# A change to a kernel

A Trainium2 kernel in raw Bass. Each change is traced through the code before it is run; then its result is given, and at the end why.

## The inputs

From the reference program:

~~~python
D_MODEL = 1024
BATCH = 1
SEQ = 512
DEPTH = 1
GRID_W = 64
CTX_LEN = 256
N_BRANCH = 4
MIX_WIDTH = D_MODEL // N_BRANCH
POOL_WINDOWS = (2, 4, 8, 16)
POOL_GROUPS = len(POOL_WINDOWS)
FNET_GROUPS = 4
HYENA_ORDER = 2
HYENA_BANDS = 16
HYENA_POS_DIM = 1 + 2 * HYENA_BANDS
HYENA_FILTER_HIDDEN = 64
HYENA_DECAY_TARGET = 1e-2
HYENA_FAST_DECAY = 0.3
HYENA_SLOW_DECAY = 1.5
HYENA_DECAY_SHIFT = 0.05
SHORT_CONV = 3
NA_HEAD_DIM = 64
NA_HEADS = MIX_WIDTH // NA_HEAD_DIM
NA_WIN_H = 8
NA_WIN_W = 16
FFN_HIDDEN = 2816
EPS = 1e-6
NEG_INF = -1e30
POOL_OFF = 0
FNET_OFF = POOL_OFF + MIX_WIDTH
HYENA_OFF = FNET_OFF + MIX_WIDTH
NA_OFF = HYENA_OFF + 3 * MIX_WIDTH
GATE_OFF = NA_OFF + 3 * MIX_WIDTH
IN_WIDTH = GATE_OFF + N_BRANCH * D_MODEL
N_MIXERS = 2
N_META = 16
FOX_HEADS = 16
FOX_HEAD_DIM = D_MODEL // FOX_HEADS
FOX_Q_BLOCK = 128
HGRN_EXPAND = 128
HGRN_HEADS = D_MODEL // HGRN_EXPAND
HGRN_DK = HGRN_EXPAND
HGRN_DV = D_MODEL // HGRN_HEADS
HGRN_CHUNK = 64
def setup_inputs(seed=0):
    out = dict(first_inputs(seed))
    for name, value in second_inputs(seed + 1).items():
        if name != "x":
            out[name + "_2"] = value
    return out
def setup_inputs(seed=0):
    import zlib
    import numpy as np
    out = dict(_drawn_inputs(seed))
    spreads = {}
    factors = {'ctx': 3.453,
     'b_mod': 4.329,
     'norm1_g': 8.0,
     'norm2_g': 7.646,
     'pool_scale': 8.0,
     'hyena_conv_b': 8.0,
     'hyena_filt_w1': 5.405,
     'hyena_filt_b1': 8.0,
     'hyena_filt_w2': 5.805,
     'hyena_filt_b2': 8.0,
     'hyena_filt_w3': 5.415,
     'hyena_filt_b3': 8.0,
     'hyena_freq': 8.0,
     'na_rpb': 8.0,
     'ffn_conv_b': 8.0,
     'attn_norm_2': 8.0,
     'ffn_norm_2': 3.906,
     'final_norm_2': 2.888,
     'fox_q_norm_2': 8.0,
     'fox_k_norm_2': 8.0}
    for name, (base, spread) in spreads.items():
        noise = np.random.default_rng([zlib.crc32(name.encode()), seed]).standard_normal(out[name].shape)
        drawn = base * np.exp(spread * noise) if base else spread * noise
        out[name] = jnp.asarray(drawn.astype(out[name].dtype))
    for name, factor in factors.items():
        out[name] = (out[name] * factor).astype(out[name].dtype)
    return out
~~~

## The kernel

This version passes the check below. Parts that the changes do not touch are left out, as marked.

~~~python
import math
import numpy as np
import concourse.bass as bass
from concourse import mybir
from concourse.alu_op_type import AluOpType as ALU
F32 = mybir.dt.float32
F32R = mybir.dt.float32r
ACT = mybir.ActivationFunctionType
AX = mybir.AxisListType
L = 512
NT = 528
D = 1024
EPS = 1e-6
PHASES = []
NPE = [0]
TWO_PI = 2.0 * math.pi
C1 = 6.28125
C2 = 0.0019350051879882812
C3 = TWO_PI - C1 - C2
MAGIC = 12582912.0
VEC = [("b_mod", 48), ("norm1_g", 8), ("norm2_g", 8), ("pool_scale", 2), ("conv_w", 18), ("conv_b", 6),
       ("skip", 4), ("fconv_w", 66), ("fconv_b", 22), ("final_g", 8), ("attn_g", 8), ("ffn_g", 8),
       ("final2_g", 8), ("cc", 16), ("q_g", 1), ("k_g", 1), ("f_b1", 1), ("f_b2", 1), ("f_freq", 1),
       ("fox_b", 1)]
VOFF = {}
NV = 0
# ... lines 27 to 30 left out
    def __init__(self, fn, waits, sem, amount):
        self.fn, self.waits, self.sem, self.amount = fn, waits, sem, amount
        self.used = False
        self.value = 0
class Queue:
    def __init__(self, sem):
        self.sem, self.items, self.last = sem, [], None
    def put(self, fn, after=(), chain=True, sem=None, amount=1):
        waits = [t for t in after if t is not None]
        if chain and self.last is not None:
            waits.append(self.last)
        for t in waits:
            t.used = True
        tok = Tok(fn, waits, sem or self.sem, amount)
        self.items.append(tok)
        self.last = tok
        return tok
    def count(self, totals):
        for t in self.items:
            if t.used or t.amount == 16:
                totals[id(t.sem)] = totals.get(id(t.sem), 0) + t.amount
                t.value = totals[id(t.sem)]
# ... lines 53 to 65 left out
def build(nc, A, out):
    U8 = 1024
    base = (nc.sbuf_base + 31) // 32 * 32
    def sbt(name, shape, dt, off):
        return nc.alloc_sbuf_tensor_at(name, shape, dt, offset=base + off)
    PS = nc.alloc_psum_tensor("PS", [128, 4096], F32)
    def bank(b, n=512, p0=0, p1=128, off=0):
        return PS[p0:p1, b * 512 + off:b * 512 + off + n]
    def sem(name):
        return nc.alloc_semaphore(name)
    PE, V, S, G, SP = (Queue(sem(n)) for n in ("s_pe", "s_dve", "s_act", "s_pool", "s_sp"))
    def mm(o, l, r, start, stop, after=()):
        NPE[0] += 2 if l.dtype == F32 else 1
        return PE.put(lambda e: e.matmul(o, l, r, start=start, stop=stop), after, chain=False)
    def tr(o, i, ident, after=()):
        NPE[0] += 1
        return PE.put(lambda e: e.transpose(o, i, ident), after, chain=False)
    def act(o, i, f, after=(), bias=None, scale=1.0, accum=None):
        kw = {} if bias is None else {"bias": bias}
        if accum is not None:
            kw["accum_out"] = accum
        return S.put(lambda e: e.activation(o, i, f, scale=scale, **kw), after)
    def tt(o, a, b, op, after=(), q=None):
        return (q or V).put(lambda e: e.tensor_tensor(o, a, b, op), after)
    def ts(o, a, s1, s2, op0, op1=None, after=(), q=None):
        if op1 is None:
            return (q or V).put(lambda e: e.tensor_scalar(o, a, s1, None, op0), after)
        return (q or V).put(lambda e: e.tensor_scalar(o, a, s1, s2, op0, op1), after)
    def stt(o, a, s, b, op0, op1, after=()):
        return V.put(lambda e: e.scalar_tensor_tensor(o, a, s, b, op0, op1), after)
    def cp(o, a, after=(), q=None):
        return (q or V).put(lambda e: e.tensor_copy(o, a), after)
    def rcp(o, a, after=()):
        return V.put(lambda e: e.reciprocal(o, a), after)
    def rmax(o, a, after=(), negate=False):
        return V.put(lambda e: e.tensor_reduce(o, a, AX.X, ALU.max, negate=negate), after)
    def memset(q, o, v, after=()):
        return q.put(lambda e: e.memset(o, v), after)
    nload = [0]
    def load(dst, src, after=(), q=None):
        nload[0] += 1
        s = sem(f"ld{nload[0]}")
        return (q or SP).put(lambda e: e.dma_start(dst, src), after, chain=False, sem=s, amount=16)
    VT = sbt("VT", [128, NV], F32, 0)
    ID = sbt("ID", [128, 128], F32, 1024 + 128)
    ONE = sbt("ONE", [128, 128], F32, 1664)
    MASK = sbt("MASK", [128, 128], F32, 2176)
    MODT = sbt("MODT", [128, 96], F32, 2688)
    SM = sbt("SM", [128, 256], F32, 3072)
    CACT = sbt("CACT", [128, 16], F32, 4096)
    CTMP = sbt("CTMP", [128, 16], F32, 4160)
    RST = sbt("RST", [128, 528], F32, 4224)
    FIX = 6400
    assert NV * 4 <= 1152
    WS = sbt("WS", [128, 3, 2048], F32, FIX)
    WH = sbt("WH", [128, 2, 2048], F32R, FIX + 24 * U8)
    WL = sbt("WL", [128, 2, 2048], F32R, FIX + 40 * U8)
    XO = FIX + 56 * U8
    XH = sbt("XH", [128, 8, NT], F32R, XO)
    XL = sbt("XL", [128, 8, NT], F32R, XO + 16896)
    SQ = sbt("SQ", [128, 8, NT], F32, XO + 16896)
    ZO = XO + 33792
    HH = sbt("HH", [128, 22, L], F32R, ZO)
    HL = sbt("HL", [128, 22, L], F32R, ZO + 45056)
    X = sbt("X", [128, 8, L], F32, ZO + 90112)
    TO = ZO + 90112 + 16384
    T = [sbt(f"T{i}", [128, L], F32, TO + 2048 * i) for i in range(3)]
    assert base + TO + 3 * 2048 <= nc.sbuf_usable_end, (base + TO + 6144, nc.sbuf_usable_end)
    def vec(name, i=0, p0=0, p1=128):
        c = VOFF[name] + i
        return VT[p0:p1, c:c + 1]
# ... lines 137 to 152 left out
    def cols(w, c, n, raw=False, k0=0, k1=8):
        chunks.append((raw, k1 - k0, n, [(0, w[:, k0:k1, c:c + n])]))
# ... lines 155 to 184 left out
    class Stream:
        def __init__(self):
            self.at = -1
            self.loaded = 0
            self.split = 0
            self.landed = {}
            self.left = {}
            self.conv = {}
            self.nconv = 0
            self.done = {}
            self.place = {}
            self.hold = False
            self.at_done = False
        def resume(self):
            self.hold = False
            self.done[self.nconv - 1] = self.done[self.nconv - 2] = PE.last
            self.at_done = True
# ... lines 202 to 231 left out
        def next(self):
            if self.at >= 0:
                if self.at_done:
                    self.at_done = False
                elif self.at in self.conv:
                    self.done[self.conv[self.at][2]] = PE.last
                elif self.at not in self.left:
                    self.left[self.at] = [PE.last]
            self.at += 1
            j = self.at
            self.loads()
            self.convert(j)
            if j + 1 in self.landed and not self.hold:
                self.convert(j + 1)
            self.loads()
            raw, nk, n, parts = chunks[j]
            if raw:
                v = WS[:, j % 3, 0:nk * n].rearrange("p (k n) -> p k n", k=nk)
                return v, None, self.landed[j]
            s = self.place[j]
            vh = WH[:, s, 0:nk * n].rearrange("p (k n) -> p k n", k=nk)
            vl = WL[:, s, 0:nk * n].rearrange("p (k n) -> p k n", k=nk)
            return vh, vl, [self.conv[j][0], self.conv[j][1]]
    W = Stream()
    free = {b: [] for b in range(8)}
    t_rst = [None]
    ring = [0]
    def take(b):
        r = free[b]
        free[b] = []
        return r
    def nextbank(banks=(0, 1, 2)):
        ring[0] += 1
        return banks[ring[0] % len(banks)]
    def prod(o, terms, after=(), first=True, last=True):
        n = len(terms)
        for i, (lh, ll, rh, rl) in enumerate(terms):
            t = mm(o, lh, rh, first and i == 0, False, after if i == 0 else ())
            t = mm(o, lh, rl, False, False)
            t = mm(o, ll, rh, False, last and i == n - 1)
        return t
    def prod32(o, terms, after=()):
        n = len(terms)
        for i, (l, r) in enumerate(terms):
            t = mm(o, l, r, i == 0, i == n - 1, after if i == 0 else ())
        return t
    def split(hi, lo, full, after=()):
        h = act(hi, full, ACT.Copy, after=after)
        l = tt(lo, full, hi.bitcast(F32), ALU.subtract, after=[h, *after])
        return [h, l]
    class Stats:
        def __init__(self, n, tiles=T):
            self.tiles = tiles
            self.n, self.k, self.free = n, 0, [None, None]
            self.blocks = [(x, min(128, n - x)) for x in range(0, n, 128)]
            self.started = False
        def to_banks(self, tile, t, last):
            fr = [] if self.started else [b for i in range(len(self.blocks)) for b in take(3 + i)]
            for i, (x, w) in enumerate(self.blocks):
                u = mm(bank(3 + i, 1, p1=w), tile[:, x:x + w], ONE[:, 0:1], not self.started, last,
                       [t, t_one, *fr] if i == 0 else ())
            self.started = True
            return u
        def add(self, src, after, direct=False):
            k, n, acc = self.k, self.n, self.tiles[2]
            self.k += 1
            if k == 0:
                self.acc = act(acc[:, 0:n], src, ACT.Square, after=[*after, *t_t, V.last])
                return
            sq = self.tiles[k % 2][:, 0:n]
            s = act(sq, src, ACT.Square, after=[*after, *t_t, self.free[k % 2], *([V.last] if k < 3 else [])])
            if direct:
                self.free[k % 2] = self.to_banks(sq, s, False)
            else:
                self.acc = self.free[k % 2] = tt(acc[:, 0:n], acc[:, 0:n], sq, ALU.add, after=[s, self.acc])
        def end(self, stat):
            blocks = self.blocks
            nb, w = len(blocks), blocks[0][1]
# ... lines 310 to 323 left out
    t_t = []
    def rms_stats(after, src, n, stat, direct=()):
        st = Stats(n)
        for k in range(8):
            st.add(src(k), after[k], k in direct)
        return st.end(stat)
    def rms_apply(st, src, n, c0, scales, shifts, dst, sq, ready=(), full=False):
        b, t = st
        rinv = b if isinstance(b, bass.AP) else bank(b, n)
# ... lines 333 to 357 left out
    def prodk(outs, terms_of, after, ready_k):
        for k in range(8):
            for x, o in enumerate(outs):
                lh, ll, rh, rl = terms_of[x][k]
                w = [*after, *ready_k[k]] if x == 0 else ()
                mm(o, lh, rh, k == 0, False, w)
                mm(o, lh, rl, False, False)
                t = mm(o, ll, rh, False, k == 7)
        return t
# ... lines 367 to 369 left out
    MROW = [sbt(f"MROW{i}", [2, 256], F32, ZO + (110 + i) * U8) for i in range(2)]
    def mark(name):
        PHASES.append((name, NPE[0]))
# ... lines 373 to 375 left out
    CA = CACT[:, :].rearrange("p (j k) -> p j k", j=2)
    MT = MODT[:, :].rearrange("p (m j) -> p m j", j=2)
    MODB = 7
    t_mod = {}
    def modchunk(i):
        w, _, ready = W.next()
        b = MODB - i % 2
        fr = take(b)
# ... lines 384 to 388 left out
        def rest():
            for m in range(2):
                t = mm(bank(b, 2, off=256 + 2 * m), mrow[:, 128 * m:128 * m + 128], ID[0:2, 0:2], True, True,
                       [row, t_id])
            t_mrow[i % 2] = [t]
            for m in range(2):
                mb = 2 * i + m
                v = ts(MODT[:, 2 * mb:2 * mb + 2], bank(b, 2, off=256 + 2 * m), vec("b_mod", mb), None, ALU.add,
                       after=[t, t_vec])
                t_mod[mb] = v
            free[b] = [v]
        return rest
    MACC = sbt("MACC", [128, 256], F32, ZO + 111 * U8)
    MSRC = sbt("MSRC", [128, 2, 4, 256], F32, ZO + 64 * U8)
    l_ms = [None, None]
    def mload(i, h, after):
        src = A["w_mod"][512 * h:512 * h + 512, 256 * i:256 * i + 256].rearrange("(k p) n -> p k n", p=128)
        l_ms[h] = load(MSRC[:, h, :, :], src, [after], G)
# ... lines 407 to 416 left out
        def rest():
            fr = take(MODB)
            for m in range(2):
                t = mm(bank(MODB, 1, off=m), MACC[:, 128 * m:128 * m + 128], ONE[:, 0:1], True, True, [v, *fr])
            t_macc[:] = [t]
            o = MODT[:, 4 * i:4 * i + 4].rearrange("p (m j) -> p m j", j=2)[:, :, 0]
            u = tt(o, bank(MODB, 2), VT[:, 2 * i:2 * i + 2], ALU.add, after=[t])
            free[MODB] = [u]
            t_mod[2 * i] = t_mod[2 * i + 1] = u
        return rest
    mark("hyena filters")
    def zone(name, shape, dt, k):
        return sbt(name, shape, dt, ZO + int(k * U8))
    KR = zone("KR", [128, 4, L], F32, 0)
    KI = zone("KI", [128, 4, L], F32, 8)
    FC = zone("FC", [128, 4, 1024], F32, 16)
    FH = zone("FH", [128, 4, 2, L], F32, 32)
    FP = zone("FP", [128, 4, L], F32, 48)
    FM = zone("FM", [128, 4, L], F32, 56)
    FD = zone("FD", [128, 4, 256], F32, 64)
    FW3 = zone("FW3", [65, 1024], F32, 68)
    FT = zone("FT", [33, L], F32, 72)
    FW1 = zone("FW1", [33, 64], F32, 74)
    FW2 = zone("FW2", [64, 64], F32, 74.25)
    FA = zone("FA", [64, L], F32, 75)
    FK = zone("FK", [64, L], F32, 77)
    FS1 = zone("FS1", [65, L], F32, 79)
    FAB = zone("FAB", [128, 2, L], F32, 81)
    FN = zone("FN", [128, 2, 256], F32, 85)
# ... lines 446 to 455 left out
    def sine(o, pre, bname, after, busy=()):
        a = ts(FA[:, :], pre, vec(bname, 0, 0, 64), vec("f_freq", 0, 0, 64), ALU.add, ALU.mult,
               after=[*after, *busy, t_vec])
        ts(FK[:, :], FA[:, :], 1.0 / TWO_PI, MAGIC, ALU.mult, ALU.add)
        ts(FK[:, :], FK[:, :], -MAGIC, None, ALU.add)
        for c in (C1, C2, C3):
            stt(FA[:, :], FK[:, :], -c, FA[:, :], ALU.mult, ALU.add)
        c = ts(FA[:, :], FA[:, :], 3.1415925, -3.1415925, ALU.min, ALU.max)
        s = act(o, FA[:, :], ACT.Sin, after=[c])
        return a, s
# ... lines 466 to 473 left out
    free[3] = free[4] = [s2]
# ... lines 475 to 478 left out
    ST = SM[:, 240:252]
# ... lines 480 to 516 left out
        free[absb[o]] = [c]
    mark("modulation of the first norm")
    CTX = zone("CTX", [128, 8, 256], F32, 16)
# ... lines 520 to 524 left out
    def scal(col):
        return lambda k: SM[:, col + k:col + k + 1]
    def vecs(name):
        return lambda k: vec(name, k)
    def modcol(part, j=0):
        return lambda k: MT[:, 8 * part + k, j:j + 1]
    def xdst(c0, n):
        return lambda k: (XH[:, k, c0:c0 + n], XL[:, k, c0:c0 + n])
    xn = rms_apply(xst, xk, L, 0, scal(A1), modcol(0), xdst(0, L), SQ, [t_a1])
    FNF = FN[:, :, :].rearrange("p o c -> p (o c)")
    for j in range(4):
        for kind, (src, dst) in enumerate(((FP, KR), (FM, KI))):
# ... lines 537 to 544 left out
    HCH = zone("HCH", [128, 8, 256], F32R, 24)
    HCL = zone("HCL", [128, 8, 256], F32R, 32)
    SQC = zone("SQC", [128, 8, 256], F32, 72)
    def terms(w, wl, c, n=128, tok=(0, L), XX=(XH, XL), nk=8, k0=0):
        return [(w[:, k, c:c + n], wl[:, k, c:c + n], XX[0][:, k0 + k, tok[0]:tok[1]],
                 XX[1][:, k0 + k, tok[0]:tok[1]]) for k in range(nk)]
    def terms_t(w, wl, tok, XX=(XH, XL)):
        return [(XX[0][:, k, tok[0]:tok[1]], XX[1][:, k, tok[0]:tok[1]], w[:, k, :], wl[:, k, :])
                for k in range(8)]
    def flat(x):
        return [t for y in x for t in y]
    mark("projections")
    YH = zone("YH", [128, 8, L], F32R, 72)
    YL = zone("YL", [128, 8, L], F32R, 88)
    PU = zone("PU", [128, 2, NT], F32, 47.75)
    FU = zone("FU", [128, 2, L], F32, 43.75)
    HV = zone("HV", [128, 6, L], F32, 52)
    Q1 = zone("Q1", [128, 2, L], F32, 64)
    K1 = zone("K1", [128, 2, L], F32, 68)
    V1 = zone("V1", [128, 4, 256], F32, 20)
    KC = zone("KC", [128, 2, 256], F32, 16)
    VC = zone("VC", [128, 2, 256], F32, 18)
    m1 = memset(G, PU[:, :, 0:8], 0.0, [t_filter, t_fpe])
    m2 = memset(G, PU[:, :, 520:528], 0.0)
    def conv3(dst, src, w, bias, after):
        a = act(dst, src, ACT.Identity, after=after, bias=bias, scale=w[1])
        stt(dst[:, 1:L], src[:, 0:L - 1], w[0], dst[:, 1:L], ALU.mult, ALU.add, [a])
        return stt(dst[:, 0:L - 1], src[:, 1:L], w[2], dst[:, 0:L - 1], ALU.mult, ALU.add)
    CLS = zone("CLS", [128, 4, 1024], F32, 88)
    CC = zone("CC", [128, 256], F32, 110.25)
    AB = zone("AB", [128, 4, 2, 256], F32, 80)
    l_cls = load(CLS[:, :, :], A["four_l"].rearrange("(k p) n -> p k n", p=128), [*flat(xn), V.last, S.last], G)
    l_cc = load(CC[:, :], A["four_c"], [*flat(xn), V.last, S.last], G)
    CNT = zone("CNT", [128, 2, L], F32, 72)
    PW = zone("PW", [128, 2, 128], F32, 111.25)
# ... lines 580 to 583 left out
    PR = zone("PR", [128, 2, L], F32, 106.125)
    def windows(part):
        if part == 0:
            for m in range(2):
                tt(P2[:, m, 1:528], PU[:, m, 0:527], PU[:, m, 1:528], ALU.add,
                   [pj["pool", 0], pj["pool", 1], m2, *flat(cn), PE.last])
            for m in range(2):
                tt(P4[:, m, 2:527], P2[:, m, 1:526], P2[:, m, 3:528], ALU.add)
            return tt(P8[:, 4:525], P4[:, 1, 2:523], P4[:, 1, 6:527], ALU.add)
        tt(PR[64:128, 1, :], P8[64:128, 4:516], P8[64:128, 12:524], ALU.add)
        cp(PR[0:64, 0, :], P2[0:64, 0, 8:520])
        cp(PR[64:128, 0, :], P4[64:128, 0, 8:520])
        cp(PR[0:64, 1, :], P8[0:64, 8:520])
        tt(CNT[:, :, :], PR[:, :, :], CNT[:, :, :], ALU.mult, [l_cnt])
        return tt(CNT[:, :, :], CNT[:, :, :], PU[:, :, 8:520], ALU.subtract)
    pj = {}
    for i in range(8):
        w, wl, ready = W.next()
        if i < 7:
            if i == 0:
                bb = [nextbank(), nextbank()]
                tf = prodk([bank(b) for b in bb], [terms(w, wl, 128 * m) for m in range(2)],
                           [*ready, *take(bb[0]), *take(bb[1])], xn)
            for m in range(2):
                if i == 0:
                    b, t = bb[m], tf
                else:
                    b = nextbank()
                    t = prod(bank(b), terms(w, wl, 128 * m), [*ready, *flat(xn), *take(b)])
                if i == 0:
                    pj["pool", m] = v = cp(PU[:, m, 8:520], bank(b), [t, m2])
                elif i == 1:
                    pj["fnet", m] = v = act(FU[:, m, :], bank(b), ACT.Copy, [t])
                elif i < 5:
                    c = 2 * (i - 2) + m
                    pj["hy", c] = v = conv3(HV[:, c, :], bank(b), [vec("conv_w", 6 * x + c) for x in range(3)],
                                            vec("conv_b", c), [t, t_fpe])
                elif i == 5:
                    pj["q", m] = v = act(Q1[:, m, :], bank(b), ACT.Copy, [t], scale=0.125)
                else:
                    pj["k", m] = v = act(K1[:, m, :], bank(b), ACT.Copy, [t])
                free[b] = [v]
            if i == 6:
                for m in range(2):
                    b = nextbank()
                    t = prod(bank(b, 256), terms(w, wl, 128 * m, tok=(0, 256), XX=(HCH, HCL)),
                             [*ready, *flat(cn), *take(b)])
                    pj["kc", m] = v = act(KC[:, m, :], bank(b, 256), ACT.Copy, [t])
                    free[b] = [v]
        else:
            for c in range(4):
                b = nextbank()
                t = prod(bank(b, 256), terms_t(w, wl, (128 * c, 128 * c + 128)), [*ready, *take(b)])
                pj["v", c] = v = act(V1[:, c, :], bank(b, 256), ACT.Copy, [t])
                free[b] = [v]
            for c in range(2):
                b = nextbank()
                t = prod(bank(b, 256), terms_t(w, wl, (128 * c, 128 * c + 128), XX=(HCH, HCL)), [*take(b)])
                pj["vc", c] = v = act(VC[:, c, :], bank(b, 256), ACT.Copy, [t])
                free[b] = [v]
        if i == 0:
# ... lines 645 to 647 left out
        if i == 2:
            cn = rms_apply(cstat.end(ST), lambda k: CTX[:, k, :], 256, 0, scal(AC), modcol(0, 1),
                           lambda k: (HCH[:, k, :], HCL[:, k, :]), SQC, [t_a1, t_fpe])
            l_cnt = load(CNT[:, :, :], A["inv_cnt"], flat(cn), G)
        if i in (5, 6):
            t_win = windows(i - 5)
    t_pe_proj = PE.last
    DM = zone("DM", [128, 4, 1024], F32, 24)
    l_dm = load(DM[:, :, :], A["dct4"].rearrange("(k p) n -> p k n", p=128), [t_pe_proj], G)
    def half(m):
        return 64 * (m % 2), 64 * (m % 2) + 64
    mark("fourier mixer")
    ab = {}
    for tb in range(4):
        b = nextbank()
        fr = take(b)
        for fb in range(2):
            t = mm(bank(b, 256, off=256 * fb), FU[:, fb, 128 * tb:128 * tb + 128], CC[:, :], True, True,
                   [l_cc, pj["fnet", 0], pj["fnet", 1], *fr])
        ab[tb] = v = cp(AB[:, tb, :, :].rearrange("p f n -> p (f n)"), bank(b), [t, pj["fnet", 1]])
        free[b] = [v]
    ysplit = {}
    for fb in range(2):
        b = nextbank()
        t = prod32(bank(b), [(AB[:, tb, fb, 128 * x:128 * x + 128], CLS[:, tb, 512 * x:512 * x + 512])
                             for tb in range(4) for x in range(2)], [l_cls, ab[3], *take(b)])
        v = cp(T[0][:, :], bank(b), [t])
        free[b] = [v]
        ysplit["f", fb] = [T, v, t]
        if fb == 0:
            a0 = v
            cpx = cp(T[1][:, :], T[0][:, :], [v])
        else:
            t_fn = t
    split(YH[:, 2, :], YL[:, 2, :], T[1][:, :], [cpx, t_fn])
    t_fs = split(YH[:, 3, :], YL[:, 3, :], T[0][:, :], [v, t_fn])
    mark("pooling mixer")
    for m in range(2):
        b = nextbank()
        t = mm(bank(b), PW[:, m, :], CNT[:, m, :], True, True, [t_win, l_pw, *take(b)])
        c = act(T[m][:, :], bank(b), ACT.Copy, [t, *t_fs], scale=vec("pool_scale", m))
        free[b] = [c]
        t_ps = split(YH[:, m, :], YL[:, m, :], T[m][:, :], [c, t_fn])
    mark("hyena mixer")
    ZT = zone("ZT", [128, 4, 256], F32, 43.75)
    ZS = zone("ZS", [128, 4, L], F32, 80)
    YP = zone("YP", [128, 4, L], F32, 96)
# ... lines 695 to 697 left out
    for n in range(2):
# ... lines 699 to 708 left out
        for j in range(4):
# ... lines 710 to 717 left out
            zc, zs = ZS[:, j, 0:256], ZS[:, j, 256:512]
            kc, ks = KR[:, j, 256 * n:256 * n + 256], KI[:, j, 256 * n:256 * n + 256]
            tp = T[2][:, 0:256]
            tt(YP[:, j, 0:256], zc, kc, ALU.mult, [a])
            tt(tp, zs, ks, ALU.mult)
            tt(YP[:, j, 0:256], YP[:, j, 0:256], tp, ALU.subtract)
            tt(YP[:, j, 256:512], zc, ks, ALU.mult)
            tt(tp, zs, kc, ALU.mult)
            t_yp = tt(YP[:, j, 256:512], YP[:, j, 256:512], tp, ALU.add)
        for cb in range(2):
            b = nextbank((5, 6))
            t = prod32(bank(b), [(YP[:, j, 256 * x + 128 * cb:256 * x + 128 * cb + 128],
                                  DM[:, j, 512 * x:512 * x + 512]) for j in range(4) for x in range(2)],
                       [t_yp, *take(b)])
            v = stt(Z1[:, cb, :] if n == 0 else T[cb][:, :], zsrc[:, cb, :], vec("skip", 2 * n + cb), bank(b),
                    ALU.mult, ALU.add, [t, t_ps[0]])
# ... lines 734 to 739 left out
        zsrc = Z1[:, :, :]
    t_hpe = t
    for cb in range(2):
        t_hs = split(YH[:, 4 + cb, :], YL[:, 4 + cb, :], T[cb][:, :], [v, t_hpe])
    mark("neighbourhood attention")
    TR = zone("TR", [64, 60, 64], F32, 0)
    BM = zone("BM", [128, 4, 896], F32, 24)
    BAND = zone("BAND", [128, 64], F32, 38)
    JJ = zone("JJ", [64, 2, 128], F32, 38.5)
    NTP = [zone(f"NTP{i}", [128, 768], F32, 52 + 3 * i) for i in range(3)]
    NPT = [zone(f"NPT{i}", [128, 6, 128], F32, 40 + 3 * i) for i in range(2)]
    AT = zone("AT", [128, 4, 4], F32, 49)
    l_tr = load(TR[:, :, :], A["rpb_rows"], [t_yp], G)
    l_bd = load(BAND[:, :], A["band"], [t_hpe], G)
    l_jj = load(JJ[:, :, :], A["flip"], [t_hpe], G)
    t_bm = None
    for h in range(4):
        for c in range(2):
            b = nextbank()
            s0 = 1 + 7 * c
            fr = take(b)
            for x in range(2):
                t = mm(bank(b, 448), JJ[:, x, :],
                       TR[:, 15 * h + s0 - x:15 * h + s0 - x + 7, :].rearrange("p a k -> p (a k)"),
                       x == 0, x == 1, [l_tr, l_jj, *fr])
            t_bm = tt(BM[:, h, 448 * c:448 * c + 448].rearrange("p (s k) -> p s k", k=64),
                      bank(b, 448).rearrange("p (s k) -> p s k", k=64),
                      BAND[:, :].unsqueeze(1).broadcast_to([128, 7, 64]), ALU.add, [t, l_bd])
            free[b] = [t_bm]
    def attention(units, scores, soften, chunks_of, pt, values, finish):
        done = {}
        def part_c(n):
            values(n, done[n])
            finish(n)
        sc = {0: scores(0)}
        pr = {0: soften(0, sc[0])}
        for n in range(units):
            if n + 1 < units:
                sc[n + 1] = scores(n + 1)
            done[n] = pt(n, pr[n])
            if n >= 1:
                part_c(n - 1)
            if n + 1 < units:
                pr[n + 1] = soften(n + 1, sc[n + 1])
        part_c(units - 1)
    def softmax(tile, w, stat, extra, after):
        m = rmax(stat[:, 0:1], tile[:, 0:w], after, negate=True)
        e = act(tile[:, 0:w], tile[:, 0:w], ACT.Exp, [m], bias=stat[:, 0:1], accum=stat[:, 1:2])
        rcp(stat[:, 2:3], stat[:, 1:2], [e])
        return ts(tile[:, 0:w], tile[:, 0:w], stat[:, 2:3], None, ALU.mult)
    pe_tr = {}
    pv_last = {}
    def na_scores(n):
        h, i = n // 4, n % 4
        b = (0, 4)[n % 2]
        a0, a1 = half(h)
        q = Q1[a0:a1, h // 2, 128 * i:128 * i + 128]
        fr = [*take(b), *take(b + 1), pj["q", h // 2], pj["k", h // 2], pj["kc", h // 2]]
        mm(bank(b), q, K1[a0:a1, h // 2, :], True, True, fr)
        return mm(bank(b + 1, 256), q, KC[a0:a1, h // 2, :], True, True)
    def na_soften(n, t):
        h, i = n // 4, n % 4
        b = (0, 4)[n % 2]
        tile = NTP[n % 3]
        old = pe_tr.get(n - 3)
        s0 = 64 * (6 - 2 * i)
        v = tt(tile[:, 0:512], bank(b), BM[:, h, s0:s0 + 512], ALU.add, [t, t_bm, old, t_hs[0]])
        c = cp(tile[:, 512:768], bank(b + 1, 256))
        free[b] = [c]
        free[b + 1] = [c]
        return softmax(tile, 768, AT[:, n % 4, :], None, [])
    def na_pt(n, p):
        fr = [*take(2), *take(3), p]
        for c in range(6):
            t = tr(PS[:, 1024 + 128 * c:1152 + 128 * c], NTP[n % 3][:, 128 * c:128 * c + 128], ID[:, :], fr)
        pe_tr[n] = t
        s = act(NPT[n % 2][:, :, :].rearrange("p c q -> p (c q)"), PS[:, 1024:1792], ACT.Copy,
                [t, pv_last.get(n - 2)])
        free[2] = free[3] = [s]
        return s
    def na_values(n, ready):
        h, i = n // 4, n % 4
        a0, a1 = half(h)
        b = 6 + h // 2
        fr = [ready, *take(b), *[pj["v", c] for c in range(4)], pj["vc", 1]]
        for c in range(6):
            v = V1[:, c, 64 * h:64 * h + 64] if c < 4 else VC[:, c - 4, 64 * h:64 * h + 64]
            t = mm(PS[a0:a1, 512 * b + 128 * i:512 * b + 128 * i + 128], v, NPT[n % 2][:, c, :], c == 0, c == 5,
                   fr if c == 0 else ())
        pv_last[n] = t
    def na_finish(n):
        if n % 8 != 7:
            return
        m = n // 8
        c = act(T[m][:, :], bank(6 + m), ACT.Copy, [pv_last[n], *t_hs])
        free[6 + m] = [c]
        split(YH[:, 6 + m, :], YL[:, 6 + m, :], T[m][:, :], [c])
    attention(16, na_scores, na_soften, None, na_pt, na_values, na_finish)
    t_y = [S.last, V.last]
    t_na_pe = PE.last
    mark("gates and branches")
    GT = [zone("GT0", [128, 8, L], F32, 0), zone("GT1", [128, 8, L], F32, 48)]
    MGH = zone("MGH", [128, 8, L], F32R, 16)
    MGL = zone("MGL", [128, 8, L], F32R, 32)
    gt_free = [[t_na_pe, *t_y], [t_na_pe, *t_y]]
    mg = []
    later = []
    for h in range(2):
        mload(8, h, t_na_pe)
    META = sbt("META", [128, 8, 16], F32, ZO + 110 * U8 + 256)
    l_meta = load(META[:, :, :], A["metaT"].rearrange("(k p) n -> p k n", p=128), [t_na_pe], G)
    allb = (0, 1, 2)
    for dd in range(4):
        g = GT[dd % 2]
        tg = {}
        for b4 in range(4):
            w, wl, ready = W.next()
            for m in range(2):
# ... lines 858 to 861 left out
                if later:
                    later.pop()()
            later.append(modchunk_v(8 + 4 * dd + b4))
        w, wl, ready = W.next()
        for m in range(2):
# ... lines 867 to 883 left out
    MSQ = [sbt(f"MSQ{i}", [128, 16], F32, ZO + 112 * U8 + 64 * i) for i in range(3)]
    MRMS = sbt("MRMS", [128, 16], F32, ZO + 112 * U8 + 192)
# ... lines 886 to 890 left out
    st = Stats(L)
    for i in range(4):
        w, wl, ready = W.next()
# ... lines 894 to 940 left out
        st = Stats(L)
# ... lines 942 to 963 left out
    def meta_apply():
        meta.extend(rms_apply((MRMS[:, :], t_mrms), mk, 16, 0, vecs("attn_g"), None, xdst(0, 16), SQ, [t_upe]))
    st = ffn_down(hid, modcol(5), meta_apply)
# ... lines 967 to 970 left out
    QT = zone("QT", [128, 8, L], F32, 0)
    KT = zone("KT", [128, 8, NT], F32, 16)
    VH = zone("VH", [128, 5, 1024], F32R, 32.5)
    VL = zone("VL", [128, 5, 1024], F32R, 52.5)
    FG = [zone(f"FG{m}", [128, L], F32, 72.5 + 2 * m) for m in range(7)] + [T[0]]
    SQQ = [zone(f"SQQ{i}", [128, NT], F32, 33 + 2.25 * i) for i in range(2)]
    SQH = zone("SQH", [128, 2, NT], F32R, 37.5)
    SQL = zone("SQL", [128, 2, NT], F32R, 42)
    E2 = zone("E2", [16, 8, 128], F32, 72.5)
    E2R = zone("E2R", [16, 8, 128], F32R, 72.5)
    KQ = zone("KQ", [16, NT], F32, 76.5)
    KQH = zone("KQH", [16, NT], F32R, 78.75)
    KQL = zone("KQL", [16, NT], F32R, 81)
    E16 = zone("E16", [128, 8, 16], F32, 83.25)
    E16R = zone("E16R", [128, 8, 16], F32R, 83.25)
    CT = sbt("CT", [16, NT], F32, TO + 2048)
    CQ = sbt("CQ", [128, 4, 16], F32, TO + 4224)
    BT = sbt("BT", [128, 4, 4], F32, TO + 4480)
# ... lines 989 to 994 left out
    def headsum(m, src, n, t, pieces):
        s = act(SQQ[m % 2][:, 0:n], src, ACT.Square, [t, sq_free[m % 2]])
        h = act(SQH[:, m % 2, 0:n], SQQ[m % 2][:, 0:n], ACT.Copy, [t_dn])
        l = tt(SQL[:, m % 2, 0:n], SQQ[m % 2][:, 0:n], SQH[:, m % 2, 0:n].bitcast(F32), ALU.subtract,
               [h, sq_free[m % 2], t_dn])
        def products(fr):
            for o, a, e in pieces:
                mm(o, E16R[:, m, :], SQH[:, m % 2, a:e], m == 0, False, [l, t_e16, *fr])
                tq = mm(o, E16R[:, m, :], SQL[:, m % 2, a:e], False, m == 7)
            sq_free[m % 2] = tq
            return tq
        return s, products
    t_kq = [None]
    def headrms(sums, last, n):
        s = act(KQ[:, 0:n], sums, ACT.Sqrt, [last, t_eps], bias=SM[0:16, 255:256], scale=1.0 / 64)
        r = rcp(KQ[:, 0:n], KQ[:, 0:n], [s])
        h = act(KQH[:, 0:n], KQ[:, 0:n], ACT.Copy, [r, t_kq[0]])
        return s, tt(KQL[:, 0:n], KQ[:, 0:n], KQH[:, 0:n].bitcast(F32), ALU.subtract, [h])
# ... lines 1013 to 1035 left out
        w, wl, ready = W.next()
# ... lines 1037 to 1056 left out
        w, wl, ready = W.next()
# ... lines 1058 to 1079 left out
        w, wl, ready = W.next()
# ... lines 1081 to 1094 left out
    FB = sbt("FB", [16, NT], F32, TO + 6144)
    FE = zone("FE", [16, NT], F32, 82)
    FO = zone("FO", [16, NT], F32, 84.25)
    w, wl, ready = W.next()
    fr = [*take(4), *take(5)]
# ... lines 1100 to 1103 left out
    free[4] = free[5] = [v]
# ... lines 1105 to 1108 left out
    v = memset(V, FO[:, :], 1.0, [t])
    v = V.put(lambda e: e.tensor_tensor_scan(CT[:, :], FO[:, :], FB[:, :], 0.0, ALU.mult, ALU.add))
    t_scan = v
    tgt = []
    for i in range(4):
        if i == 3:
            W.hold = True
        w, wl, ready = W.next()
        for m in range(2):
# ... lines 1118 to 1120 left out
            free[b] = [s]
            tgt.append(s)
        if i == 1:
            fr = take(0)
            for x in range(4):
                t = tr(bank(0, 16, off=16 * x), CT[:, 16 + 128 * x:144 + 128 * x], ID[0:16, 0:16], [t_scan, *fr])
            t_cq = cp(CQ[:, :, :].rearrange("p i h -> p (i h)"), bank(0, 64), [t])
            free[0] = [t_cq]
            t_ct = ts(CT[:, :], CT[:, :], -1.0, None, ALU.mult)
    t_last_proj = PE.last
    def room(name, shape, dt, k):
        return sbt(name, shape, dt, XO + int(k * U8))
    KS = [room(f"KS{i}", [128, NT], F32R, 2.0625 * i) for i in range(2)]
    NM = [room(f"NM{i}", [128, 1344], F32, 8.25 + 5.25 * i) for i in range(2)]
    NCK = [room(f"NCK{i}", [128, NT], F32, (18.75, 29)[i]) for i in range(2)]
    FTP = [room(f"FTP{i}", [128, NT], F32, 20.8125 + 2.0625 * i) for i in range(3)]
    FTP.append(sbt("FTP3", [128, NT], F32, TO + 6144))
    TF = room("TF", [128, L], F32, 27)
    WO = (FIX + 24 * U8, FIX + 40 * U8)
    PT = [[sbt(f"PT{g}{j}", [128, 1920], F32R, WO[j] + 6656 * g) for j in range(2)] for g in range(2)]
    PM = [room(f"PM{j}", [16, L], F32R, 4.125 + 2 * j) for j in range(2)]
    QS = [sbt(f"QS{i}", [128, L], F32R, WO[i] + 14 * U8) for i in range(2)]
    QO = zone("QO", [128, 8, L], F32R, 0)
    KO = zone("KO", [128, 8, NT], F32R, 16)
    mark("fox attn")
    units = [(h, i) for h in range(16) for i in range(4)]
    U0 = [0, 144, 416, 816]
    l_nck, t_nm, t_score, t_ttr, t_exp, t_p, t_tr, t_pt, t_pv, conv = {}, {}, {}, {}, {}, {}, {}, {}, {}, {}
    t_xo = []
    t_pm = {}
    def fx_bias(h):
        src = CT[h:h + 1, :].unsqueeze(1).broadcast_to([1, 128, NT])
        l_nck[h] = l = load(NCK[h % 2][:, :], src, [t_ct, t_last_proj, t_nm.get(4 * h - 5)])
        for i in range(4):
            w = 144 + 128 * i
            o = NM[h % 2]
            g = ts(o[:, U0[i]:U0[i] + w], NCK[h % 2][:, 0:w], CQ[:, i, h:h + 1], None, ALU.add,
                   after=[l, t_cq, t_ttr.get(4 * (h - 2) + i), t_last_proj], q=G)
            d = o[:, U0[i] + w - 128:U0[i] + w]
            t_nm[4 * h + i] = tt(d, d, MASK[:, :], ALU.add, [t_mask], q=G)
    def fx_split(m, x):
        src, n = (KT[:, m, :], NT) if x else (QT[:, m, :], L)
        hi, lo = (KS if x else QS)[m % 2], (KO if x else QO)[:, m, :]
        conv[m, x] = split(hi[:, 0:n], lo, src, [t_last_proj, tqn, tkn, t_score.get(8 * (m - 2) + 7)])
    def fx_scores(n):
        h, i = units[n]
        a0, a1 = half(h)
        m = h // 2
        b = n % 2
        w = 144 + 128 * i
        off = 248 if i == 3 else 0
        pieces = [(0, 264), (264, 528)] if i == 3 else [(0, w)]
        fr = [*take(b), *(take(2) if i == 3 else ()), *conv[m, 0], *conv[m, 1]]
        ql, qh = QO[a0:a1, m, 128 * i:128 * i + 128], QS[m % 2][a0:a1, 128 * i:128 * i + 128]
# ... lines 1175 to 1180 left out
    def fx_max(n):
        h, i = units[n]
        w = 144 + 128 * i
        o = 512 * (n % 2) + (248 if i == 3 else 0)
        src, nm, tile = PS[:, o:o + w], NM[h % 2][:, U0[i]:U0[i] + w], FTP[n % 4]
        acc = BT[:, n % 4, 0:1]
        t_ttr[n] = v = V.put(lambda e: e.tensor_tensor_reduce(tile[:, 0:w], src, nm, -1.0, 3.0e38, ALU.add, ALU.min,
                                                             acc), [t_score[n], t_nm[n], t_tr.get(n - 4)])
        free[n % 2] = [v]
        if i == 3:
            free[2] = [v]
    def fx_exp(n):
        w = 144 + 128 * units[n][1]
        tile = FTP[n % 4]
        t_exp[n] = act(tile[:, 0:w], tile[:, 0:w], ACT.Exp, [t_ttr[n]], bias=BT[:, n % 4, 0:1], scale=-1.0,
                       accum=BT[:, n % 4, 1:2])
    def fx_rcp(n):
        t_p[n] = rcp(BT[:, n % 4, 2:3], BT[:, n % 4, 1:2], [t_exp[n]])
    def fx_scale(n):
        w = 144 + 128 * units[n][1]
        tile = FTP[n % 4]
        t_p[n] = act(tile[:, 0:w], tile[:, 0:w], ACT.Copy, [t_p[n]], scale=BT[:, n % 4, 2:3])
    def fx_tr(n):
        h, i = units[n]
        tile = FTP[n % 4]
        fr = [*take(3 + n % 2), *(take(5) if i == 0 else ()), t_p[n]]
        for c in range(i + 1):
            t = tr(bank(3 + n % 2, 128, off=128 * c), tile[:, 16 + 128 * c:144 + 128 * c], ID[:, :], fr)
        t_tr[n] = tr(bank(5, 128, p1=16, off=128 * i), tile[:, 0:16], ID[:, :], fr)
    def fx_parts(n, j):
        h, i = units[n]
        out = [(PT[h % 2][j][:, 128 * i:128 * i + 384 * (i + 1)].rearrange("p (c s) -> p c s", s=384)[:, :, 0:128],
                bank(3 + n % 2, 128 * (i + 1)).rearrange("p (c q) -> p c q", q=128), t_pv.get(h - 2))]
        if i == 3:
            out.append((PM[j][:, :], bank(5, p1=16), t_pm.get(h - 1)))
        return out
    def fx_hi(n):
        for o, src, old in fx_parts(n, 0):
            t_pt[n] = act(o, src, ACT.Copy, [t_tr[n], old])
    def fx_lo(n):
        for (o, src, old), (hi, _, _) in zip(fx_parts(n, 1), fx_parts(n, 0)):
            v = tt(o, src, hi.bitcast(F32), ALU.subtract, [t_pt[n], old])
            if o.shape[0] == 128:
                free[3 + n % 2] = [v]
        if units[n][1] == 3:
            free[5] = [v]
        t_pt[n] = v
    def fx_values(h, c):
        m = h // 2
        a0, a1 = half(h)
# ... lines 1231 to 1234 left out
        vh, vl = (z[0:p, c, 128 * m:128 * m + 128] for z in (VH, VL))
        ph, pl = ((PM[j][:, :] if c == 4 else PT[h % 2][j][:, 4 * q0:3 * q0 + 512]) for j in range(2))
# ... lines 1237 to 1245 left out
        free[b] = [v]
# ... lines 1247 to 1282 left out
    st = Stats(L)
    for i in range(4):
        w, wl, ready = W.next()
# ... lines 1286 to 1305 left out
    st = ffn_down(hid, None)
# ... lines 1307 to 1320 left out
        def _(e):
            PE.emit(e)
        @block.vector
        def _(e):
            V.emit(e)
        @block.scalar
        def _(e):
            S.emit(e)
        @block.gpsimd
        def _(e):
            G.emit(e)
        @block.sync
        def _(e):
            SP.emit(e)
            for s, v in end:
                e.wait_ge(s, v)
def constants():
# ... lines 1338 to 1358 left out
    tt = np.arange(L)
    inv = np.zeros((128, 2, L))
    for g, win in enumerate((2, 4, 8, 16)):
        lo = np.clip(tt - win // 2, 0, L)
        hi = np.clip(tt - win // 2 + win, 0, L)
# ... lines 1364 to 1367 left out
    band = np.tile(np.where(ok, 0.0, -1e30), (2, 1))
# ... lines 1369 to 1383 left out
def pack(x):
    A = {}
    vecs = np.zeros((128, NV), np.float32)
    def put(name, a):
        vecs[:a.shape[0], VOFF[name]:VOFF[name] + a.shape[1]] = a
    def cols(a):
        return a.reshape(-1, 128).T
# ... lines 1391 to 1436 left out
def kernel(**inputs):
# ... lines 1438 to 1444 left out
    for name, a in arrays.items():
        a = np.ascontiguousarray(a)
        feed[f"in_{name}"] = a
        aps[name] = nc.dram_tensor(f"in_{name}", a.shape, _mybir.dt.from_np(a.dtype), kind="ExternalInput").ap()
    out = nc.dram_tensor("out_0", (D, L), _mybir.dt.float32, kind="ExternalOutput").ap()
# ... lines 1450 to 1453 left out
~~~

## The check

Each version is built for the chip and then run in the instruction-level simulator with its race detector on. The run must end, and the outputs must be finite and agree with the reference within bounds. A version can fail by a data race, a semaphore race, a deadlock, NaN or inf, wrong values, a read of memory that it has not written, or a refusal by the build. The simulator fills memory that was never written with NaN and refuses most reads of bytes that still belong to an earlier tile.

## Change 1, to the kernel above

~~~diff
--- before.py
+++ after.py
@@ -598,6 +598,8 @@
         return tt(CNT[:, :, :], CNT[:, :, :], PU[:, :, 8:520], ALU.subtract)
     pj = {}
     for i in range(8):
+        if i == 7:
+            W.hold = True
         w, wl, ready = W.next()
         if i < 7:
             if i == 0:
@@ -656,6 +658,14 @@
     l_dm = load(DM[:, :, :], A["dct4"].rearrange("(k p) n -> p k n", p=128), [t_pe_proj], G)
     def half(m):
         return 64 * (m % 2), 64 * (m % 2) + 64
+    WO = (FIX + 24 * U8, FIX + 40 * U8)
+    Q1H = sbt("Q1H", [128, 2, L], F32R, WO[0] + 12 * U8)
+    K1H = sbt("K1H", [128, 2, L], F32R, WO[1] + 12 * U8)
+    Q1L = zone("Q1L", [128, 2, L], F32R, 64)
+    K1L = zone("K1L", [128, 2, L], F32R, 68)
+    KCL = zone("KCL", [128, 2, 256], F32R, 16)
+    qks = split(Q1H[:, :, :], Q1L[:, :, :], Q1[:, :, :], [pj["q", 0], pj["q", 1], t_pe_proj])
+    qks += split(K1H[:, :, :], K1L[:, :, :], K1[:, :, :], [pj["k", 0], pj["k", 1], t_pe_proj])
     mark("fourier mixer")
     ab = {}
     for tb in range(4):
@@ -746,9 +756,6 @@
     BM = zone("BM", [128, 4, 896], F32, 24)
     BAND = zone("BAND", [128, 64], F32, 38)
     JJ = zone("JJ", [64, 2, 128], F32, 38.5)
-    NTP = [zone(f"NTP{i}", [128, 768], F32, 52 + 3 * i) for i in range(3)]
-    NPT = [zone(f"NPT{i}", [128, 6, 128], F32, 40 + 3 * i) for i in range(2)]
-    AT = zone("AT", [128, 4, 4], F32, 49)
     l_tr = load(TR[:, :, :], A["rpb_rows"], [t_yp], G)
     l_bd = load(BAND[:, :], A["band"], [t_hpe], G)
     l_jj = load(JJ[:, :, :], A["flip"], [t_hpe], G)
@@ -766,75 +773,106 @@
                       bank(b, 448).rearrange("p (s k) -> p s k", k=64),
                       BAND[:, :].unsqueeze(1).broadcast_to([128, 7, 64]), ALU.add, [t, l_bd])
             free[b] = [t_bm]
-    def attention(units, scores, soften, chunks_of, pt, values, finish):
-        done = {}
-        def part_c(n):
-            values(n, done[n])
-            finish(n)
-        sc = {0: scores(0)}
-        pr = {0: soften(0, sc[0])}
-        for n in range(units):
-            if n + 1 < units:
-                sc[n + 1] = scores(n + 1)
-            done[n] = pt(n, pr[n])
-            if n >= 1:
-                part_c(n - 1)
-            if n + 1 < units:
-                pr[n + 1] = soften(n + 1, sc[n + 1])
-        part_c(units - 1)
-    def softmax(tile, w, stat, extra, after):
-        m = rmax(stat[:, 0:1], tile[:, 0:w], after, negate=True)
-        e = act(tile[:, 0:w], tile[:, 0:w], ACT.Exp, [m], bias=stat[:, 0:1], accum=stat[:, 1:2])
-        rcp(stat[:, 2:3], stat[:, 1:2], [e])
-        return ts(tile[:, 0:w], tile[:, 0:w], stat[:, 2:3], None, ALU.mult)
-    pe_tr = {}
-    pv_last = {}
+    KCH = zone("KCH", [128, 2, 256], F32R, 40)
+    VHN = zone("VHN", [128, 6, 256], F32R, 42)
+    VLN = zone("VLN", [128, 6, 256], F32R, 18)
+    NTP = [zone(f"NTP{i}", [128, 768], F32, 52 + 3 * i) for i in range(4)]
+    AT = zone("AT", [128, 4, 8], F32, 39.5)
+    NPT = [[sbt(f"NPT{g}{j}", [128, 6, 2, 128], F32R, WO[j] + 6 * U8 * g) for j in range(2)] for g in range(2)]
+    kcs = split(KCH[:, :, :], KCL[:, :, :], KC[:, :, :], [pj["kc", 0], pj["kc", 1], t_hpe])
+    split(VHN[:, 2:6, :], VLN[:, 2:6, :], V1[:, :, :], [*[pj["v", c] for c in range(4)], t_hpe, t_yp])
+    vs = split(VHN[:, 0:2, :], VLN[:, 0:2, :], VC[:, :, :], [pj["vc", 0], pj["vc", 1]])
+    n_score, n_ttr, n_exp, n_p, n_tr, n_pt, n_pv = {}, {}, {}, {}, {}, {}, {}
     def na_scores(n):
         h, i = n // 4, n % 4
-        b = (0, 4)[n % 2]
+        m, b, b2 = h // 2, n % 2, (2, 5)[n % 2]
         a0, a1 = half(h)
-        q = Q1[a0:a1, h // 2, 128 * i:128 * i + 128]
-        fr = [*take(b), *take(b + 1), pj["q", h // 2], pj["k", h // 2], pj["kc", h // 2]]
-        mm(bank(b), q, K1[a0:a1, h // 2, :], True, True, fr)
-        return mm(bank(b + 1, 256), q, KC[a0:a1, h // 2, :], True, True)
-    def na_soften(n, t):
+        qh, ql = (x[a0:a1, m, 128 * i:128 * i + 128] for x in (Q1H, Q1L))
+        fr = [*take(b), *take(b2), *qks, *kcs]
+        for o, kh, kl in ((bank(b), K1H[a0:a1, m, :], K1L[a0:a1, m, :]),
+                          (bank(b2, 256), KCH[a0:a1, m, :], KCL[a0:a1, m, :])):
+            mm(o, qh, kh, True, False, fr)
+            mm(o, qh, kl, False, False)
+            t = mm(o, ql, kh, False, True)
+        n_score[n] = t
+    def na_max(n):
         h, i = n // 4, n % 4
-        b = (0, 4)[n % 2]
-        tile = NTP[n % 3]
-        old = pe_tr.get(n - 3)
+        tile, st = NTP[n % 4], AT[:, n % 4, :]
         s0 = 64 * (6 - 2 * i)
-        v = tt(tile[:, 0:512], bank(b), BM[:, h, s0:s0 + 512], ALU.add, [t, t_bm, old, t_hs[0]])
-        c = cp(tile[:, 512:768], bank(b + 1, 256))
-        free[b] = [c]
-        free[b + 1] = [c]
-        return softmax(tile, 768, AT[:, n % 4, :], None, [])
-    def na_pt(n, p):
-        fr = [*take(2), *take(3), p]
+        src, bm = bank(n % 2), BM[:, h, s0:s0 + 512]
+        v = V.put(lambda e: e.tensor_tensor_reduce(tile[:, 0:512], src, bm, -1.0, 3.0e38, ALU.add, ALU.min,
+                                                   st[:, 0:1]), [n_score[n], t_bm, n_tr.get(n - 4), t_hs[0]])
+        free[n % 2] = [v]
+        n_ttr[n] = rmax(st[:, 1:2], bank((2, 5)[n % 2], 256), negate=True)
+        n_p[n] = tt(st[:, 2:3], st[:, 0:1], st[:, 1:2], ALU.min)
+    def na_exp(n):
+        tile, st = NTP[n % 4], AT[:, n % 4, :]
+        act(tile[:, 0:512], tile[:, 0:512], ACT.Exp, [n_p[n]], bias=st[:, 2:3], scale=-1.0, accum=st[:, 3:4])
+        n_exp[n] = act(tile[:, 512:768], bank((2, 5)[n % 2], 256), ACT.Exp, [n_score[n]], bias=st[:, 2:3],
+                       accum=st[:, 4:5])
+        free[(2, 5)[n % 2]] = [n_ttr[n], n_exp[n]]
+    def na_rcp(n):
+        st = AT[:, n % 4, :]
+        tt(st[:, 3:4], st[:, 3:4], st[:, 4:5], ALU.add, [n_exp[n]])
+        n_p[n] = rcp(st[:, 5:6], st[:, 3:4])
+    def na_scale(n):
+        tile = NTP[n % 4]
+        n_p[n] = act(tile[:, :], tile[:, :], ACT.Copy, [n_p[n]], scale=AT[:, n % 4, 5:6])
+    def na_tr(n):
+        for x in range(2):
+            fr = [n_p[n], *take(3 + x)]
+            for c in range(3):
+                t = tr(bank(3 + x, 128, off=128 * c), NTP[n % 4][:, 384 * x + 128 * c:384 * x + 128 * c + 128],
+                       ID[:, :], fr)
+            n_tr[n, x] = t
+        n_tr[n] = t
+    def na_parts(n):
+        g = n // 2
+        n_pt[n] = []
+        for x in range(2):
+            hi, lo = (z[:, 3 * x:3 * x + 3, n % 2, :] for z in NPT[g % 2])
+            src = bank(3 + x, 384).rearrange("p (c q) -> p c q", q=128)
+            h = act(hi, src, ACT.Copy, [n_tr[n, x], n_pv.get(g - 2), t_pe_proj])
+            v = tt(lo, src, hi.bitcast(F32), ALU.subtract, [h])
+            free[3 + x] = [v]
+            n_pt[n].append(v)
+    def na_values(g):
+        h = g // 2
+        m, b = h // 2, 6 + h % 2
+        a0, a1 = half(h)
+        hi, lo = NPT[g % 2]
+        o = bank(b, 256, off=256 * (g % 2))
+        fr = [*n_pt[2 * g + 1], *vs, *(take(b) if g % 2 == 0 else ())]
         for c in range(6):
-            t = tr(PS[:, 1024 + 128 * c:1152 + 128 * c], NTP[n % 3][:, 128 * c:128 * c + 128], ID[:, :], fr)
-        pe_tr[n] = t
-        s = act(NPT[n % 2][:, :, :].rearrange("p c q -> p (c q)"), PS[:, 1024:1792], ACT.Copy,
-                [t, pv_last.get(n - 2)])
-        free[2] = free[3] = [s]
-        return s
-    def na_values(n, ready):
-        h, i = n // 4, n % 4
-        a0, a1 = half(h)
-        b = 6 + h // 2
-        fr = [ready, *take(b), *[pj["v", c] for c in range(4)], pj["vc", 1]]
-        for c in range(6):
-            v = V1[:, c, 64 * h:64 * h + 64] if c < 4 else VC[:, c - 4, 64 * h:64 * h + 64]
-            t = mm(PS[a0:a1, 512 * b + 128 * i:512 * b + 128 * i + 128], v, NPT[n % 2][:, c, :], c == 0, c == 5,
-                   fr if c == 0 else ())
-        pv_last[n] = t
-    def na_finish(n):
-        if n % 8 != 7:
-            return
-        m = n // 8
-        c = act(T[m][:, :], bank(6 + m), ACT.Copy, [pv_last[n], *t_hs])
-        free[6 + m] = [c]
-        split(YH[:, 6 + m, :], YL[:, 6 + m, :], T[m][:, :], [c])
-    attention(16, na_scores, na_soften, None, na_pt, na_values, na_finish)
+            vh, vl = (x[:, (c + 2) % 6, 128 * m:128 * m + 128] for x in (VHN, VLN))
+            ph, pl = (x[:, c, :, :].rearrange("p i q -> p (i q)") for x in (hi, lo))
+            mm(o, vh, ph, c == 0, False, fr)
+            mm(o, vh, pl, False, False)
+            t = mm(o, vl, ph, False, c == 5)
+        n_pv[g] = t
+        if g % 2:
+            c = act(T[m][a0:a1, :], bank(b, p0=a0, p1=a1), ACT.Copy, [t, *t_hs])
+            free[b] = [c]
+            if h % 2:
+                split(YH[:, 6 + m, :], YL[:, 6 + m, :], T[m][:, :], [c])
+    na_scores(0)
+    for n in range(16 + 5):
+        if n + 1 < 16:
+            na_scores(n + 1)
+        if 3 <= n < 19:
+            na_tr(n - 3)
+        if 2 <= n < 18:
+            na_scale(n - 2)
+        if 3 <= n < 19:
+            na_parts(n - 3)
+        if n < 16:
+            na_max(n)
+            na_exp(n)
+        if 1 <= n < 17:
+            na_rcp(n - 1)
+        if 5 <= n and n % 2:
+            na_values((n - 5) // 2)
+    W.resume()
     t_y = [S.last, V.last]
     t_na_pe = PE.last
     mark("gates and branches")
@@ -1136,7 +1174,6 @@
     FTP = [room(f"FTP{i}", [128, NT], F32, 20.8125 + 2.0625 * i) for i in range(3)]
     FTP.append(sbt("FTP3", [128, NT], F32, TO + 6144))
     TF = room("TF", [128, L], F32, 27)
-    WO = (FIX + 24 * U8, FIX + 40 * U8)
     PT = [[sbt(f"PT{g}{j}", [128, 1920], F32R, WO[j] + 6656 * g) for j in range(2)] for g in range(2)]
     PM = [room(f"PM{j}", [16, L], F32R, 4.125 + 2 * j) for j in range(2)]
     QS = [sbt(f"QS{i}", [128, L], F32R, WO[i] + 14 * U8) for i in range(2)]
~~~

### Trace

1. The diff, hunk by hunk.
- Projection loop: `W.hold = True` before `W.next()` at i = 7.
- After `t_pe_proj`: `WO`; `Q1H`, `K1H` in the upper 4 KiB of WH and WL; `Q1L`, `K1L`, `KCL` over Q1, K1, KC; two splits of Q and K.
- Attention set-up: old NTP, NPT, AT and the helpers go. `KCH` is at 40, `VHN` at 42, `VLN` at 18, four `NTP` from 52, `AT` at 39.5, `NPT` in WH/WL.
- New pipeline: score banks 0/1 and 2/5, transpose banks 3/4, value banks 6/7, products of F32R pairs, `W.resume()` after it.
- The later `WO` definition goes.

2. WH and WL bytes. Each is [128,2,2048] of 4 bytes, 16 KiB. One NPT tile is 6·2·128·4 = 6144 bytes, so g = 0 covers 0–6 KiB and g = 1 covers 6–12 KiB. Q1H is 2·512·4 = 4096 bytes at 12–16 KiB, and so is K1H. Two NPT tiles and Q1H or K1H fill each area exactly, with no overlap.

3. Can a weight conversion write there meanwhile? At i = 6, `self.convert(j + 1)` has already made chunk i = 7. At i = 7, `and not self.hold` blocks the following chunk. Both Q/K splits wait for `t_pe_proj`, the last projection matmul. The Trainium skill's TensorE page states that matmuls start and complete in program order, so earlier slot reads are finished. The first NPT writes also name `t_pe_proj`. No printed `W.next()` lies between i = 7 and `W.resume()`; `convert`, `loads` and some hyena lines are left out.

4. Resumption. `resume` sets both `done[nconv-1]` and `done[nconv-2]` to PE.last, here the last matmul of `na_values(7)`, and `at_done` keeps the next call from changing the record. That matmul follows every read of Q1H, K1H and NPT on PE. The V reads of `hi.bitcast(F32)` come before it too, through `n_pt`. How `convert` takes its waits is left out; what the printed record offers it covers both slots.

5. In-place splits. `split` issues S `h` reading the full tile, then V `l` with `after=[h, *after]`, writing over it. Element positions are identical: Q1L is at 64, K1L at 68, KCL at 16. VLN rows 0:2 are bytes 18–20, exactly VC; rows 2:6 are 20–24, exactly V1. Each subtraction reads and writes the same elements in F32 width, so no unread neighbour is overwritten, even with a half-split stream. PE reads them under their F32R names after `qks`, `kcs` or `vs`. `vs` holds only the second V split, but S and V are chained by `waits.append(self.last)`, so the first is covered.

6. Zone map during attention: TR is 0–15 (60·64·4 = 15360 bytes), KCL 16–18, VLN 18–24, BM 24–38, BAND 38–38.25, JJ 38.5–39.5, AT 39.5–39.625, KCH 40–42, VHN 42–48, NTP 52–64, Q1L/K1L 64–72, YH from 72. These are disjoint.

7. Do older users linger there? DM at 24–40 and ZT at 43.75–47.75 feed PE until `t_hpe`, named by the KCH and VHN splits. VHN's last 0.25 KiB lies on PU; V read PU in `windows`, the pooling matmul waits `t_win`, and PE order leads to `t_hpe`. HV at 52–64 now lies wholly under NTP, where 61–64 is new. The first writer is V, chained after the V stt reads, with `t_hs[0]` for S and `n_score` for PE. Z1's address is left out; if it touched 40–48, its last V reader precedes `t_hs`, whose S copy precedes the KCH copy on the chained S queue. Closed.

8. Index trips.
- n = 0: scores(1), max(0), exp(0).
- n = 1: scores(2), max/exp(1), rcp(0).
- n = 2: scale(0).
- n = 3: tr(0), scale(1), parts(0).
- n = 5: tr(2), parts(2), values(0), using `n_pt[1]` made at n = 4.
- n = 7: parts(4) has g = 2 and takes `n_pv.get(0)`, set at n = 5.
- n = 11: parts(8), g = 4, takes `n_pv[2]`, set at n = 9.
- n = 16, 17, 18: rcp(15), scale(15), tr/parts(15).
- n = 19: values(7). n = 20 does nothing.
Every fetched token exists.

9. NTP and AT reuse. max(n) waits `n_tr.get(n - 4)`, issued in iteration n − 1; that integer key is set to the x = 1 transpose, last on PE. tr(n − 4) waited for scale(n − 4), the last reader of AT column 5. Columns 512:768 are written by the second exp, chained behind the first, which waits `n_p[n]` on V after max(n). Each tile is full before scale reads all 768 columns.

10. PSUM banks. scores(n+1) takes banks (n+1)%2 and 2/5, freed by max(n−1) and by `[n_ttr, n_exp]` of n−1. Do V and S read bank 2/5 together? V's `rmax` precedes V's `tt` giving `n_p`, which S's first exp awaits, so S reads after V. Banks 3/4: S `h`, then V `l` with `[h]`, then free; V on bank 3 beside S on bank 4 are different banks. Bank 6/7: `take` occurs for even g. Odd g writes columns 256–511 after even g has completed; its start clears bits over the bank, not data, by the Trainium skill's PSUM page, and nothing accumulates into columns 0–255 again. Head h + 2 waits for copy `c`.

11. Could the queues block each other? In iteration n, PE asks V/S for results of iteration n−1. S runs scale(n−2), hi(n−3), exp(n); V runs lo(n−3), max(n), rcp(n−1). hi waits tr(n−3), issued before it; lo waits hi; exp waits max, whose score and old transpose were issued earlier. No edge points to a later item, so no cycle.

12. Arithmetic. The reduce stores −(src+bm) and its minimum, −max; `rmax` with negate gives the context's −max; `ALU.min` yields −(overall max). The first exp uses scale −1 on the negated values, the second uses the PSUM value directly, both with bias `st[:, 2:3]`. The masked 1e30 is finite and exponentiates to 0. Sums 3 and 4 are added before the reciprocal. Values: `(c + 2) % 6` gives 2,3,4,5,0,1, the V1 chunks then VC, matching tile columns 0–511 then 512–767. vh has 128 columns, both heads, and the copy keeps rows a0:a1. The column offset 256·(g%2) covers query blocks 0,1 then 2,3.

13. Operand rules. The `tensor_tensor_reduce` has one PSUM and one SBUF input; the lo subtraction likewise. Outputs to SBUF start at 0, or at a0 with PSUM a0. Score outputs are 512 and 256 columns and value outputs 256, each in one bank. hi/lo slices [128,3,128] match src. F32R operands are all written under F32R names. GpSimd gains nothing.

14. Hand-over. T[m] copies wait `t_hs`; the odd head's split of T[m] follows both half copies on S. GT, MG and MSRC (64–72, over Q1L/K1L) come after `t_na_pe` and `t_y`. `WO` now stands earlier in the same function with the same values, so PT and QS keep theirs.

15. Weighing. No fault is found in the printed lines. The riskiest new access is NPT and Q1H/K1H inside the weight slots, closed by `and not self.hold` with the `t_pe_proj` waits on entry and by `done[...] = PE.last` on exit. What remains rests on left-out stream lines. The forecast is that the version passes.

Verdict before the run: it passes the check (chance of passing: 83 in 100).

### Result

The version passed the check.

## Why change 1 passed

A near version read memory that it had not written, or went out of bounds:

~~~text
RuntimeError: Attempt to read data for sbuf tensor VLN_129 (id: 86) accessed memory that's potentially conflicting with
  - NTP0_130 (line 70, 
~~~

From that version to this one:

~~~diff
--- before.py
+++ after.py
@@ -776,11 +776,11 @@
     KCH = zone("KCH", [128, 2, 256], F32R, 40)
     VHN = zone("VHN", [128, 6, 256], F32R, 42)
-    VLN = zone("VLN", [128, 6, 256], F32R, 48)
+    VLN = zone("VLN", [128, 6, 256], F32R, 18)
     NTP = [zone(f"NTP{i}", [128, 768], F32, 52 + 3 * i) for i in range(4)]
     AT = zone("AT", [128, 4, 8], F32, 39.5)
     NPT = [[sbt(f"NPT{g}{j}", [128, 6, 2, 128], F32R, WO[j] + 6 * U8 * g) for j in range(2)] for g in range(2)]
     kcs = split(KCH[:, :, :], KCL[:, :, :], KC[:, :, :], [pj["kc", 0], pj["kc", 1], t_hpe])
-    split(VHN[:, 0:4, :], VLN[:, 0:4, :], V1[:, :, :], [*[pj["v", c] for c in range(4)], t_hpe, t_yp])
-    vs = split(VHN[:, 4:6, :], VLN[:, 4:6, :], VC[:, :, :], [pj["vc", 0], pj["vc", 1]])
+    split(VHN[:, 2:6, :], VLN[:, 2:6, :], V1[:, :, :], [*[pj["v", c] for c in range(4)], t_hpe, t_yp])
+    vs = split(VHN[:, 0:2, :], VLN[:, 0:2, :], VC[:, :, :], [pj["vc", 0], pj["vc", 1]])
     n_score, n_ttr, n_exp, n_p, n_tr, n_pt, n_pv = {}, {}, {}, {}, {}, {}, {}
     def na_scores(n):
@@ -845,5 +845,5 @@
         fr = [*n_pt[2 * g + 1], *vs, *(take(b) if g % 2 == 0 else ())]
         for c in range(6):
-            vh, vl = (x[:, c, 128 * m:128 * m + 128] for x in (VHN, VLN))
+            vh, vl = (x[:, (c + 2) % 6, 128 * m:128 * m + 128] for x in (VHN, VLN))
             ph, pl = (x[:, c, :, :].rearrange("p i q -> p (i q)") for x in (hi, lo))
             mm(o, vh, ph, c == 0, False, fr)
~~~

The easiest place to break is the home of `VLN`. `VLN` is `[128, 6, 256]` in F32R: 6·256·4 = 6144 bytes, or 6 KiB per partition. In the near version it starts at 48 and ends at 54, while `NTP0` starts at 52, so 2 KiB are shared. The message names exactly that pair: a read of `VLN` conflicting with `NTP0`. `na_max(0)` writes `NTP0`, and `na_values` still reads `VLN` for every head afterwards.

This version uses `VLN = zone("VLN", [128, 6, 256], F32R, 18)`, bytes 18 to 24 KiB. That is `VC` (18 to 20) followed by `V1` (20 to 24), and `BM` starts at 24. The reordering follows from it: rows 0:2 take the split of `VC` and rows 2:6 that of `V1`, so each low part replaces its own source element by element, after the high part has been copied (`after=[h, *after]`). `(c + 2) % 6` gives 2, 3, 4, 5, 0, 1, which restores the token order of the probability chunks.

The space rule comes from the code's offsets; the refusal of the overlapped read comes from the message.

The trace in hindsight. The forecast was right. Steps 5, 6 and 12 decided it: the in-place `VLN`, the disjoint map with `NTP` at 52 to 64, and the rotated chunk order.

Step 14 is false in "GT, MG and MSRC (64–72, over Q1L/K1L) come after `t_na_pe` and `t_y`". The load into `MSRC` is given only `t_na_pe`, by `mload(8, h, t_na_pe)`. That is enough, because the matmuls before `t_na_pe` waited for the `Q1L` and `K1L` splits through `qks`.

Steps 3 and 4 rest on the left-out `convert` and `loads`, and step 7 partly on the unseen address of `Z1`. The pass settles these for the simulator, not for the chip.

To carry over. When a split buffer is placed over its own source in a packed zone, compute its byte end against each live neighbour, check that every row overwrites only its own source, and check that readers follow the new row order.
